# A change to a kernel

A Trainium2 kernel in Tile. Each change is traced through the code before it is run; then its result is given, and at the end why.

## The inputs

From the reference program:

~~~python
D_MODEL = 1024
BATCH = 1
SEQ = 256
DEPTH = 2
GRID_W = 64
CTX_LEN = 256
EPS = 1e-6
NEG_INF = -1e30
POOL_GROUPS = 4
POOL_GROUP_DIM = 128
POOL_DIM = POOL_GROUPS * POOL_GROUP_DIM
POOL_WINDOWS = (2, 4, 8, 16)
HEAD_DIM = 64
N_HEADS = 8
N_KV_HEADS = 2
GQA_GROUP = N_HEADS // N_KV_HEADS
Q_DIM = N_HEADS * HEAD_DIM
KV_DIM = N_KV_HEADS * HEAD_DIM
AB_IN_DIM = POOL_DIM + Q_DIM + 2 * KV_DIM
AB_OUT_DIM = POOL_DIM + Q_DIM
WINDOW = 128
BLOCK = 128
ROPE_THETA = 10000.0
GDN_HEADS = 8
GDN_HEAD_DIM = 128
GDN_DIM = GDN_HEADS * GDN_HEAD_DIM
CONV_K = 5
CHUNK = 64
GDN_IN_DIM = 4 * GDN_DIM + 4 * GDN_HEADS
D_FF = 2816
N_EXPERTS = 8
TOP_K = 2
D_EXPERT = 3584
kernel_name = 'hybrid_pool_swa_gdn_moe_dit'
_drawn_inputs = setup_inputs
def setup_inputs(seed: int = 0) -> dict:
    key = jax.random.key(seed)
    ks = jax.random.split(key, 40)
    f32 = jnp.float32
    D = D_MODEL
    def nrm(i, shape, scale):
        return jax.random.normal(ks[i], shape, f32) * scale
    def gain(i, n):
        return 1.0 + 0.05 * jax.random.normal(ks[i], (n,), f32)
    dt = jnp.exp(jax.random.uniform(ks[27], (2, GDN_HEADS), f32, minval=math.log(1e-3), maxval=math.log(1e-1)))
    dt_bias = dt + jnp.log(-jnp.expm1(-dt))
    return {
        'x': nrm(0, (BATCH, SEQ, D), 1.0),
        'c': nrm(1, (BATCH, D), 1.0),
        'ctx': nrm(2, (BATCH, CTX_LEN, D), 1.0),
        'c_ctx': nrm(3, (D,), 1.0),
        'l0_mod_w': nrm(4, (D, 6 * D), 0.5 * D ** -0.5),
        'l0_mod_b': nrm(5, (6 * D,), 0.02),
        'l0_mix_pre': gain(6, D),
        'l0_mix_post': gain(7, D),
        'l0_ffn_pre': gain(8, D),
        'l0_ffn_post': gain(9, D),
        'l0_w_in': nrm(10, (D, AB_IN_DIM), D ** -0.5),
        'l0_pool_w': nrm(11, (POOL_GROUPS, POOL_GROUP_DIM, POOL_GROUP_DIM), POOL_GROUP_DIM ** -0.5),
        'l0_pool_scale': gain(12, POOL_DIM),
        'l0_sinks': nrm(13, (N_HEADS,), 0.5),
        'l0_w_out': nrm(14, (AB_OUT_DIM, D), AB_OUT_DIM ** -0.5),
        'l0_ffn_w1': nrm(15, (D, D_FF), D ** -0.5),
        'l0_ffn_w3': nrm(16, (D, D_FF), D ** -0.5),
        'l0_ffn_w2': nrm(17, (D_FF, D), D_FF ** -0.5),
        'l1_mod_w': nrm(18, (D, 6 * D), 0.5 * D ** -0.5),
        'l1_mod_b': nrm(19, (6 * D,), 0.02),
        'l1_mix_pre': gain(20, D),
        'l1_mix_post': gain(21, D),
        'l1_ffn_pre': gain(22, D),
        'l1_ffn_post': gain(23, D),
        'l1_w_in': nrm(24, (D, GDN_IN_DIM), D ** -0.5),
        'l1_conv_w': nrm(25, (CONV_K, 3 * GDN_DIM), CONV_K ** -0.5),
        'l1_a_log': jnp.log(jax.random.uniform(ks[26], (2, GDN_HEADS), f32, minval=1.0, maxval=16.0)),
        'l1_dt_bias': dt_bias,
        'l1_out_norm': gain(28, GDN_HEAD_DIM),
        'l1_w_out': nrm(29, (GDN_DIM, D), GDN_DIM ** -0.5),
        'l1_router': nrm(30, (D, N_EXPERTS), D ** -0.5),
        'l1_moe_w1': nrm(31, (N_EXPERTS, D, D_EXPERT), D ** -0.5),
        'l1_moe_w3': nrm(32, (N_EXPERTS, D, D_EXPERT), D ** -0.5),
        'l1_moe_w2': nrm(33, (N_EXPERTS, D_EXPERT, D), D_EXPERT ** -0.5),
    }
def setup_inputs(seed=0):
    import zlib
    import numpy as np
    out = dict(_drawn_inputs(seed))
    spreads = {}
    factors = {'l0_sinks': 8.0, 'l1_mix_post': 2.87, 'l1_ffn_post': 4.36, 'l1_out_norm': 2.668}
    for name, (base, spread) in spreads.items():
        noise = np.random.default_rng([zlib.crc32(name.encode()), seed]).standard_normal(out[name].shape)
        drawn = base * np.exp(spread * noise) if base else spread * noise
        out[name] = jnp.asarray(drawn.astype(out[name].dtype))
    for name, factor in factors.items():
        out[name] = (out[name] * factor).astype(out[name].dtype)
    return out
~~~

## The kernel

This version passes the check below. Parts that the changes do not touch are left out, as marked.

~~~python
import math
from contextlib import ExitStack
import numpy as np
import concourse.bass as bass
import concourse.tile as tile
from concourse import mybir
from concourse._compat import with_exitstack
F32 = mybir.dt.float32
F32R = mybir.dt.float32r
I32 = mybir.dt.int32
BF16 = mybir.dt.bfloat16
AF = mybir.ActivationFunctionType
OP = mybir.AluOpType
AX = mybir.AxisListType
P = 128
D = 1024
KD = D // P
SEQ = 256
# ... lines 19 to 22 left out
NE = 8
FE = 3584
NCH = FE // 512
HD = 128
NH = 8
BIG = 1e30
CAP = 128
SMALL = 64
NSM = 4
NLEAD = 3
NW = 28
NU = 10
# ... lines 35 to 46 left out
_CONST_COLS = {}
def _constants():
# ... lines 49 to 65 left out
    cols, at = [], 0
# ... lines 67 to 72 left out
def _mixer_constants():
# ... lines 74 to 76 left out
    pos = [(t // 64).astype(np.float32), (t % 64).astype(np.float32)]
# ... lines 78 to 99 left out
def _layout(i):
# ... lines 101 to 127 left out
    for h0 in range(0, NH, 2):
        for c in (1, 2, 0, 3):
            for h in (h0, h0 + 1):
                at = c * NH * HD + h * HD
# ... lines 132 to 147 left out
class Ctx:
    pass
@with_exitstack
def trunk(ctx, tc, I, out, dbg=None, stop=None):
    nc = tc.nc
    dbg = dbg or {}
    V, S, G, TE = nc.vector, nc.scalar, nc.gpsimd, nc.tensor
# ... lines 155 to 157 left out
    wp = ctx.enter_context(tc.tile_pool(name="wp", bufs=3))
# ... lines 159 to 161 left out
    def psA():
        return pa.tile([P, 512], F32, tag="A", name="psA")
    def psB():
        return pb.tile([P, 512], F32, tag="B", name="psB")
    def f(ap):
        return ap.bitcast(F32)
# ... lines 168 to 174 left out
    def C(name):
        at, n = _CONST_COLS[name]
        return cst[:, at:at + n]
    ident = C("ident")
# ... lines 179 to 199 left out
    def load(src, pool=None):
# ... lines 201 to 203 left out
    def split_w(src, n=1024):
        both_ = wp.tile([P, 2, n], F32R, tag="w", name="w")
        hi, lo = both_[:, 0], both_[:, 1]
        S.activation(hi, src, AF.Copy)
        V.tensor_sub(lo, src, f(hi))
        return hi, lo
    def mm3w(ps, ah, al, bh, bl, start, stop):
        TE.matmul(ps, ah, bh, start=start, stop=False)
        TE.matmul(ps, al, bh, start=False, stop=False)
        TE.matmul(ps, ah, bl, start=False, stop=stop)
    def mm3(ps, ah, al, bh, bl, start, stop):
        TE.matmul(ps, ah, bh, start=start, stop=False)
        TE.matmul(ps, ah, bl, start=False, stop=False)
        TE.matmul(ps, al, bh, start=False, stop=stop)
# ... lines 218 to 226 left out
        S.activation(r, ss, AF.Ln, bias=eps, scale=scale)
        S.activation(r, r, AF.Exp, scale=-0.5)
# ... lines 229 to 242 left out
    def to_hT(xns, r, ab, ps_of, name):
        A, B = ab
        both_ = hp.tile([P, KD, 2, SEQ], F32R, tag="hx", name=name + "x")
# ... lines 246 to 265 left out
    def post_begin(ps, grow, ss, w2, junk_of=None):
        junk = (junk_of or w2)()
        S.activation(junk, ps, AF.Square, accum_out=ss)
# ... lines 269 to 286 left out
    hp = ctx.enter_context(tc.tile_pool(name="hp", bufs=2))
# ... lines 288 to 292 left out
    S.activation(ce, cT, AF.Exp, scale=-1.0)
    V.tensor_scalar(ce, ce, 1.0, None, op0=OP.add)
# ... lines 295 to 302 left out
    def hT_tiles(n=T):
        hi, lo = [], []
        for i in range(2):
            both_ = hp.tile([P, 2, KD // 2, n], F32R, tag="hx", name="hh")
# ... lines 307 to 331 left out
    gq = gqs.enter_context(tc.tile_pool(name="gq", bufs=2))
# ... lines 333 to 339 left out
    for t in range(4):
        src = I["x"] if t < 2 else I["ctx"]
# ... lines 342 to 353 left out
    def mod_begin(l, j, load=load, raws=None):
        vec = j // 2
        raws = raws or mod_load(l, j, load)
        ps = psB()
# ... lines 358 to 369 left out
    def mod_end(begun_):
        l, j, pt = begun_
        vec, half = j // 2, j % 2
        if vec in (2, 5):
            post = w2()
            src = I[l + "_post"][vec // 3:vec // 3 + 1, half * 512:(half + 1) * 512]
# ... lines 376 to 383 left out
        else:
# ... lines 385 to 391 left out
            if vec in (1, 4):
# ... lines 393 to 395 left out
                ks = slice(half * 4, (half + 1) * 4)
# ... lines 397 to 416 left out
    with ExitStack() as mx:
# ... lines 418 to 577 left out
        def read(qt):
# ... lines 579 to 582 left out
            for kt in range(nt):
# ... lines 584 to 595 left out
                at = (k0 // P + kt) * P
# ... lines 597 to 669 left out
    def ffn(half, acc_of, up_of, load, fill=lambda s: None):
        hi, hilo = hid["f", half][0], wide["f", half]
        acc = {}
        def up(s):
            g_ = w2()
            for b in range(2):
                raw = load(I["ffn13"][2 * s + b])
                hs = w2()
                for i in range(2):
                    ps2 = up_of()
                    wh, wl = split_w(raw[:, i * 1024:(i + 1) * 1024])
                    for k in range(KD):
                        c = slice(k * P, (k + 1) * P)
                        if k < KD - 1:
                            TE.matmul(ps2, wh[:, c], hilo[:, k], start=k == 0, stop=False)
                        TE.matmul(ps2[:, 0:SEQ], wl[:, c], hi[:, k], start=False, stop=False)
                        if k == KD - 1:
                            TE.matmul(ps2, wh[:, c], hilo[:, k], start=False, stop=True)
                    h_ = hs[:, i * SEQ:(i + 1) * SEQ]
                    S.activation(h_, ps2[:, SEQ:], AF.Copy)
                    V.tensor_add(h_, h_, ps2[:, 0:SEQ])
                ps = hs
                gs = g_[:, b * SEQ:(b + 1) * SEQ]
                sg = w2()[:, :SEQ]
                if half:
                    S.activation(sg, ps[:, :SEQ], AF.Silu)
                else:
                    S.activation(sg, ps[:, :SEQ], AF.Tanh, scale=0.5)
                    V.scalar_tensor_tensor(sg, sg, 1.0, ps[:, :SEQ], op0=OP.add, op1=OP.mult)
                V.tensor_mul(gs, sg, ps[:, SEQ:])
                yield True
            gh = gq.tile([P, 512], F32R, tag="gh", name="gh")
            gl = gq.tile([P, 512], F32R, tag="gl", name="gl")
            if half:
                S.activation(gh, g_, AF.Copy)
                V.tensor_sub(gl, g_, f(gh))
            else:
                S.activation(gh, g_, AF.Copy, scale=0.5)
                V.scalar_tensor_tensor(gl, g_, 0.5, f(gh), op0=OP.mult, op1=OP.subtract)
            parts.append((gh, gl))
        def down(s):
            raw = load(I["ffn2"][s])
            gh, gl = parts.pop(0)
            if not acc:
                for t in range(2):
                    for n in range(2):
                        acc[t, n] = acc_of()
            for q in range(2):
                fb = 2 * s + q
                wh, wl = split_w(raw[:, q * 1024:(q + 1) * 1024])
                for t in range(2):
                    for n in range(2):
                        tt = slice(q * SEQ + t * P, q * SEQ + (t + 1) * P)
                        c = slice(n * 512, (n + 1) * 512)
                        mm3w(acc[t, n], gh[:, tt], gl[:, tt], wh[:, c], wl[:, c], fb == 0, fb == FFB - 1)
            yield True
# ... lines 726 to 746 left out
    for _ in to_hT([xnf[2], xnf[3]], 1, AB["l0", 1], psB, "f"):
# ... lines 748 to 772 left out
        for g_ in gens:
            yield from g_
    flow((ffn(1, psA, psB, slab0, fill), 1))
    down = ffn(0, psB, psA, load)
    flow((stream_hT(1, psA), 1), (down, R0), lead=True)
    l0.close()
    l1 = ExitStack()
    lp = l1.enter_context(tc.tile_pool(name="lp", bufs=1, reuse_waits="tile", side="right"))
    up = l1.enter_context(tc.tile_pool(name="up", bufs=NU, reuse_waits="tile", side="right"))
    xp = l1.enter_context(tc.tile_pool(name="xp", bufs=NP, reuse_waits="tile", side="right"))
# ... lines 783 to 786 left out
    def u2():
        return up.tile([P, 512], F32, tag="u2", name="u2")
# ... lines 789 to 799 left out
    V.tensor_scalar(onorm, onorm, 0.5, None, op0=OP.mult)
# ... lines 801 to 813 left out
    def col(i):
        return slice(i * P, (i + 1) * P)
    def decays(half):
        jh, jl = hid["j", half]
        ps = psA()
# ... lines 819 to 824 left out
        ps = psA()
# ... lines 826 to 838 left out
        S.activation(sgn, sgn, AF.Exp, scale=-1.0)
        S.activation(sgn, sgn, AF.Ln, bias=1.0)
# ... lines 841 to 847 left out
        ps = psA()
# ... lines 849 to 867 left out
    def blocks(p_, c, half, ps_of):
        jh, jl = hid["j", half]
        raw = load(I["w_qkvz"][p_, c])
        ps = ps_of()
        for h in range(2):
            wh, wl = split_w(raw[:, h * 1024:(h + 1) * 1024])
# ... lines 874 to 878 left out
        for ps in blocks(p_, c, half, ps_of):
# ... lines 880 to 892 left out
        S.activation(th, o, AF.Tanh, scale=0.5)
        V.scalar_tensor_tensor(o, th, 1.0, o, op0=OP.add, op1=OP.mult)
        ps = ps_of()
# ... lines 896 to 906 left out
    def turned(src, ps_of, dst):
        ps = ps_of()
# ... lines 909 to 912 left out
    def staggered(gens, lag):
        active, at = [], 0
# ... lines 915 to 971 left out
        ps = psA()
# ... lines 973 to 978 left out
    def scores(u):
        g = decay[u.half]
        h0 = 2 * u.p
        u.P, u.QK = [], []
        for t in range(2):
# ... lines 984 to 992 left out
            def masked(dst, op):
                for d in range(2):
                    sg = 1 - 2 * d
# ... lines 996 to 1006 left out
            kk = psA()
# ... lines 1008 to 1011 left out
    def read_scores(u):
        for t in range(2):
            kk = psA()
# ... lines 1015 to 1019 left out
    def eliminate(us):
# ... lines 1021 to 1032 left out
        Y = w2()
# ... lines 1034 to 1052 left out
    def inverse(u, t):
        Pt = u.P[t].rearrange("p (s i) -> p s i", s=4)
        Ye = u2()
        for d in range(2):
            src = u.Y[t][d]
            src = (src[:, :, ::-1] if d == 0 else src)[:, :, None, :].to_broadcast([P, 2, 8, 16])
# ... lines 1059 to 1063 left out
        ps = psA()
# ... lines 1065 to 1069 left out
        ps = mm_heads(lambda i: Po[:, col(i)], lambda i: X[:, col(i)])
# ... lines 1071 to 1079 left out
        ps = psA()
# ... lines 1081 to 1088 left out
        ps = psA()
# ... lines 1090 to 1096 left out
        ps = psA()
# ... lines 1098 to 1105 left out
    def scan(u):
# ... lines 1107 to 1113 left out
        for step in range(2):
# ... lines 1115 to 1128 left out
            last = lat and step == 1
# ... lines 1130 to 1136 left out
            if lat:
# ... lines 1138 to 1142 left out
                for d in range(2):
                    ot = u.o[:, 256 * tt[d]:256 * tt[d] + 256]
                    src = ps5[:, 256 * d:256 * d + 256]
# ... lines 1146 to 1149 left out
                    for h in range(2):
                        V.scalar_tensor_tensor(ot[:, col(h)], ps4[:, col(2 * d + h)], g.eg[:, d, tt[d], h0 + h:h0 + h + 1],
                                               ot[:, col(h)], op0=OP.mult, op1=OP.add)
            if not last:
                if step == 0:
                    ps = psA()
                    for i in range(4):
                        TE.transpose(ps[:, col(i)], u.kT[:, col(i)], ident)
                    kr = u2()
                    S.activation(kr, ps, AF.Copy)
                ps3 = mm_heads(lambda i: kr[:, ht(*tile_(i))], lambda i: vs[:, col(i)])
                sn = w2()
                if st is None:
                    S.activation(sn, ps3, AF.Copy)
                else:
                    for i in range(4):
                        h, t = tile_(i)
                        V.scalar_tensor_tensor(sn[:, col(i)], st[:, col(i)], g.cd[:, i // 2, t, h0 + h:h0 + h + 1],
                                               ps3[:, col(i)], op0=OP.mult, op1=OP.add)
# ... lines 1169 to 1172 left out
    def gated(u):
# ... lines 1174 to 1179 left out
        if not yhl:
            both_ = hp.tile([P, 2, KD, SEQ], F32R, tag="hx", name="yh")
            yhl.extend(both_[:, i] for i in range(2))
        yh, yl = yhl
        yield True
        on = u2()
        ps = psA()
        for t in range(2):
            for h in range(2):
                i = 2 * t + h
                S.activation(on[:, col(i)], u.o[:, col(i)], AF.Copy, scale=ss[:, i:i + 1])
                TE.transpose(ps[:, ht(h, t)], on[:, col(i)], ident)
        y = u2()
        V.scalar_tensor_tensor(y, ps, onorm, u.gate, op0=OP.mult, op1=OP.mult)
# ... lines 1194 to 1197 left out
    def front(us, cond):
        yield from until(cond)
        for u in us:
            yield from until(lambda: u.kT is not None)
            yield from scores(u)
        yield from eliminate(us)
        for u in us:
            u.step = 1
    def back(us):
        a, b = us
        yield from until(lambda: a.step and b.step)
        def inv(u):
            u.T = {}
            u.step = 2
            yield from both(inverse(u, 0), inverse(u, 1))
            u.step = 3
        def rest(u):
            yield from until(lambda: u.vr is not None)
            if u.half == 0:
                yield from until(lambda: u.qT is not None)
                yield from read_scores(u)
            yield from scan(u)
            u.step = 4
            if u.half == 0:
                yield from until(lambda: u.gate is not None)
                yield from gated(u)
            u.step = 5
        yield from inv(a)
        yield from both(inv(b), rest(a))
        yield from rest(b)
    def quad(i, half):
        us = []
        for p_ in (2 * i, 2 * i + 1):
            u = Ctx()
            u.p, u.half = p_, half
            u.kT = u.vr = u.qT = u.gate = None
            u.step = 0
            u.home = dict(k=w2, P=w2, QK=w2)
            us.append(u)
# ... lines 1237 to 1243 left out
    def pipe(gens):
        yield from staggered(gens, LAG)
        ended.append(True)
# ... lines 1247 to 1250 left out
    for u in r0:
        u.may_start = u.may_go = lambda: 0 in decay
        u.may_end = lambda: r0[0].step >= W0
    for u in q0:
        u.home = dict(k=w2, P=x2, QK=w2)
    r1[0].home = dict(k=g2("gh"), P=g2("gl"), QK=x2)
    r1[1].home = dict(k=g2("gh"), P=x2, QK=x2 if NP > 5 else w2)
    for u in r1:
        u.may_start = lambda: q1[1].step >= W1
        u.may_go = lambda: r0[0].step >= W2
        u.may_end = lambda: r1[0].step >= W3
    parts = [project(us, us[0].half, psB if us[0].half == 0 else psA) for us in (q0, q1, r0, r1)]
    todo = []
    for part in ORDER.split():
        at = 2 * "kvqg".index(part[0])
        todo += parts[int(part[1])][at:at + 2]
    acc = {}
    A1, B1 = AB["l1", 1]
    def turned_logits(ps, src, first, last):
        tr = psA()
        for j in range(4):
            TE.transpose(tr[:, col(j)], src[:, col(j)], ident)
# ... lines 1273 to 1275 left out
        for j in range(4):
            TE.matmul(ps[:, 0:NE], T_[:, col(j)], rgain[:, (0 if first else 4) + j, :], start=first and j == 0,
                      stop=last and j == 3)
    def old_logits():
        V.tensor_mul(rgain, router, A1[:, :, 0:1].to_broadcast([P, KD, NE]))
        ps = psA()
        for k in range(KD):
            TE.matmul(ps[:, 0:NE], B1[:, k, 0:1].to_broadcast([P, P]), router[:, k, :], start=k == 0, stop=k == KD - 1)
        V.tensor_copy(rshift, ps[:, 0:NE])
        yield True
        for t in range(2):
            ps = psB()
            for n in range(2):
                for _ in turned_logits(ps, xt[t][:, n * 512:(n + 1) * 512], n == 0, n == 1):
                    pass
                yield True
            V.tensor_copy(lgold[:, t], ps[:, 0:NE])
    def output():
        yield from gates()
        yield from old_logits()
        yield from until(lambda: ended)
        for t in range(2):
            for n in range(2):
                acc[t, n] = psB()
        for s in range(4):
            yield from until(lambda: (r0 + r1)[s].step >= 5)
            raw = load(I["w_out1"][s])
            w = [split_w(raw[:, q * 1024:(q + 1) * 1024]) for q in range(2)]
            def product(t, n, q):
                k = 2 * s + q
                c = slice(n * 512, (n + 1) * 512)
                mm3w(acc[t, n], yhl[0][:, k, col(t)], yhl[1][:, k, col(t)], w[q][0][:, c], w[q][1][:, c],
# ... lines 1308 to 1320 left out
    flow((after(front(q0, lambda: True), back(q0), back(q1), back(r0), back(r1)), lambda: (RC, RC2)[0 in decay]),
         (after(decays(1), front(q1, lambda: q0[0].step >= F0), front(r0, lambda: q1[0].step >= F1),
                front(r1, lambda: r0[0].step >= F2)), lambda: (RF, RF2)[0 in decay]),
         (pipe(todo), lambda: (RP, RP2)[0 in decay]),
         (after(down, stream_hT(0, psB), decays(0)), RD),
         (after(until(lambda: 0 in decay and r0[0].step >= M0), output()), RO))
    l1.close()
    gqs.close()
    if stop == "l1":
        wk.close()
        return
    rw2 = ctx.enter_context(tc.tile_pool(name="rw2", bufs=NR, reuse_waits="tile", side="right"))
    turn = [0]
    spare = {}
    def slab(src):
        turn[0] += 1
        if turn[0] in spare:
            t = spare[turn[0]]()
            nc.sync.dma_start(t, src)
            return t
        return load(src, rw2)
    def split_slab(src):
        hi = rawp.tile([P, 2048], F32R, tag="raw", name="whi")
        lo = wp.tile([P, 2048], F32R, tag="w", name="wlo")
        S.activation(hi, src, AF.Copy)
        V.tensor_sub(lo, src, f(hi))
        return hi, lo
    raw2 = hp.tile([P, 2, 2048], F32, tag="hx", name="raw")
    for j, tag in enumerate(("hh", "hl")):
        spare[1 + j] = lambda j=j: raw2[:, j]
        spare[NR + 3 + j] = lambda tag=tag: mo.tile([P, 2048], F32, tag=tag, name="raw")
    region = ExitStack()
    region.enter_context(tc.manual_schedule(engines={mybir.EngineType.DVE, mybir.EngineType.Activation,
                                                     mybir.EngineType.PE}))
    raws0 = [slab(I[n][0, 0, 0]) for n in ("moe1", "moe3")]
    ready = [split_w(raws0[0][:, 0:1024])]
    grow = rows["l1", 2, 0]
    y = [Ctx(), Ctx()]
    def gained(t, n):
        S.activation(y[t].junk[n], acc[t, n], AF.Square, accum_out=y[t].ss[:, n:n + 1])
# ... lines 1361 to 1367 left out
        V.scalar_tensor_tensor(xs, y[t].tmp[n], y[t].r2, xs, op0=OP.mult, op1=OP.add)
# ... lines 1369 to 1371 left out
    for t in range(2):
# ... lines 1373 to 1376 left out
        y[t].lg = psB()
        y[t].turned = [turned_logits(y[t].lg, y[t].tmp[n], n == 0, n == 1) for n in range(2)]
# ... lines 1379 to 1382 left out
    for n in range(2):
        next(a.turned[n])
    next(a.turned[0], None)
# ... lines 1386 to 1390 left out
    ready.append(split_w(raws0[1][:, 0:1024]))
    next(b.turned[0])
    next(a.turned[1], None)
    next(b.turned[1])
    squares(0)
    for n in range(2):
        next(b.turned[n], None)
# ... lines 1398 to 1401 left out
    wk.close()
    mo = ctx.enter_context(tc.tile_pool(name="mo", bufs=1, reuse_waits="tile"))
    tm = ctx.enter_context(tc.tile_pool(name="tm", bufs=4, reuse_waits="tile"))
    def m2():
        return tm.tile([P, 512], F32, tag="m2", name="m2")
    lg = mo.tile([P, 2, NE], F32, name="lg")
    yacc = []
    xnh = mo.tile([P, 2, D], F32R, name="xnh")
    xnl = mo.tile([P, 2, D], F32R, name="xnl")
    def normed(t):
        for n in range(2):
            s = slice(n * 512, (n + 1) * 512)
            xn = m2()
            V.tensor_scalar(xn, xt[t][:, s], y[t].r3, None, op0=OP.mult)
            S.activation(xnh[:, t, s], xn, AF.Copy)
            y[t].xn = getattr(y[t], "xn", []) + [xn]
    def lows(t, n):
        s = slice(n * 512, (n + 1) * 512)
# ... lines 1420 to 1425 left out
    rank = mo.tile([P, 2, NE], F32, name="rank")
    picked = mo.tile([P, 2, NE], BF16, name="picked")
    def ranks(t):
        hf = mo.tile([P, SEQ], F32, tag="hf", name="hf", bufs=2)
        more, same = (hf[:, i * NE * NE:(i + 1) * NE * NE].rearrange("p (e j) -> p e j", e=NE) for i in range(2))
        other = lg[:, t, None, :].to_broadcast([P, NE, NE])
        mine = lg[:, t, :, None].to_broadcast([P, NE, NE])
        V.tensor_tensor(same, other, mine, op=OP.is_equal)
        V.tensor_tensor(more, other, mine, op=OP.is_gt)
# ... lines 1435 to 1448 left out
    ps = psB()
# ... lines 1450 to 1454 left out
    pos = mo.tile([P, 2, NE], F32, name="pos")
    V.scalar_tensor_tensor(pos, picked, -4096.0, ps[:, 0:2 * NE].rearrange("p (t e) -> p t e", t=2),
                           op0=OP.mult, op1=OP.add)
    most = mo.tile([P, 1], F32, name="most")
    dump("pos", pos)
    iota = C("iota")
    comb = mo.tile([P, 2, NE], F32, name="comb")
    most_i = mo.tile([P, 1], I32, name="most_i")
    totals = ps
    def gains():
        ohs = []
        for r in range(2):
            oh_ = mo.tile([P, 2, NE], F32, name=f"oh{r}")
            V.tensor_scalar(oh_, rank, float(r), None, op0=OP.is_equal)
            ohs.append(oh_)
        v0 = mo.tile([P, 2], F32, name="v0")
        V.tensor_reduce(v0, lg, axis=AX.X, op=OP.max)
        V.tensor_mul(lg, lg, ohs[1])
        e2 = mo.tile([P, 2], F32, name="e2")
        V.tensor_reduce(e2, lg, axis=AX.X, op=OP.add)
        V.tensor_sub(e2, e2, v0)
        S.activation(e2, e2, AF.Exp)
        g1 = mo.tile([P, 2], F32, name="g1")
        V.tensor_scalar(g1, e2, 1.0, None, op0=OP.add)
        V.reciprocal(g1, g1)
        V.tensor_mul(e2, e2, g1)
        V.tensor_mul(comb, ohs[0], g1[:, :, None].to_broadcast([P, 2, NE]))
        V.tensor_mul(ohs[1], ohs[1], e2[:, :, None].to_broadcast([P, 2, NE]))
        V.tensor_add(comb, comb, ohs[1])
        dump("comb", comb)
    nq = NE - 1
    perm = mo.tile([P, nq, nq], F32, name="perm")
    over = mo.tile([P, NE], F32, name="over")
    index = mo.tile([P, nq], I32, name="index")
    pos_s = mo.tile([P, 2, nq], F32, name="pos_s")
    comb_s = mo.tile([P, 2, nq], F32, name="comb_s")
    fold = mo.tile([P, SMALL], F32, name="fold")
    def square(tile_):
        return tile_[:, :nq * nq].rearrange("p (a b) -> p a b", a=nq)
    def sort():
        key = mo.tile([P, SEQ], F32, tag="hf", name="hf", bufs=2)
        tmp = mo.tile([P, SEQ], F32, tag="hf", name="hf", bufs=2)
        numbers = iota[:, 1:NE]
        keys, ranks_ = key[:, 0:nq], key[:, NE:NE + nq]
        V.scalar_tensor_tensor(keys, totals[:, 2 * NE + 1:3 * NE], float(NE), numbers, op0=OP.mult, op1=OP.add)
        V.tensor_tensor(square(tmp), keys[:, None, :].to_broadcast([P, nq, nq]),
                        keys[:, :, None].to_broadcast([P, nq, nq]), op=OP.is_lt)
        V.tensor_reduce(ranks_, square(tmp), axis=AX.X, op=OP.add)
        V.tensor_tensor(perm, ranks_[:, None, :].to_broadcast([P, nq, nq]),
                        iota[:, 0:nq, None].to_broadcast([P, nq, nq]), op=OP.is_equal)
        V.tensor_mul(square(tmp), perm, numbers[:, None, :].to_broadcast([P, nq, nq]))
        V.tensor_reduce(key[:, 2 * NE:2 * NE + nq], square(tmp), axis=AX.X, op=OP.add)
        V.tensor_copy(index, key[:, 2 * NE:2 * NE + nq])
        for src, dst in ((pos, pos_s), (comb, comb_s)):
            for t in range(2):
                V.tensor_mul(square(tmp), perm, src[:, t, None, 1:NE].to_broadcast([P, nq, nq]))
                V.tensor_reduce(dst[:, t], square(tmp), axis=AX.X, op=OP.add)
        V.tensor_scalar(over[:, 0:1], eps, 0.0, None, op0=OP.mult)
        V.tensor_scalar(over[:, 1:NE], ranks_, float(NSM), float(CAP - SMALL), op0=OP.is_lt, op1=OP.mult)
        V.tensor_add(key[:, 4 * NE:5 * NE], over, totals[:, 2 * NE:3 * NE])
        V.tensor_reduce(most, key[:, 4 * NE:5 * NE], axis=AX.X, op=OP.max)
        V.tensor_copy(most_i, most)
        V.tensor_add(fold, ident[:, 0:SMALL], ident[:, SMALL:2 * SMALL])
    def gathered(k, rhs, n, dst):
        ps = psA()
        for xn in (xnh, xnl):
# ... lines 1521 to 1545 stand in the diff
    def route_small(x):
        oh = mo.tile([P, 2, NSM, 2, SMALL], F32R, name="ohs")
        for e in range(NSM):
            for t in range(2):
                V.tensor_scalar(oh[:, t, e], iota[:, None, 0:SMALL].to_broadcast([P, 2, SMALL]), -4096.0,
# ... lines 1551 to 1656 stand in the diff
            if not yacc:
                yacc_ = mo.tile([P, 2, D], F32, tag="hh", name="yacc")
                yacc.extend(yacc_[:, t] for t in range(2))
            for n in range(2):
                s = slice(n * 512, (n + 1) * 512)
                S.activation(yh_[:, s], y[n], AF.Copy)
                V.tensor_sub(yl_[:, s], y[n], f(yh_[:, s]))
            yield
            for t in range(2):
                for n in range(2):
                    s = slice(n * 512, (n + 1) * 512)
# ... lines 1668 to 1684 stand in the diff
    region.close()
    expert(lambda n, c, s: I[n][0, c, s], large[0], lambda t: comb[:, t, 0:1], True)
    small = []
    oTs = mo.tile([P, NSM, 2, P], F32R, name="oTs")
    xs_ = hp.tile([P, KD, NSM, P], F32R, tag="hx", name="xs")
    def sorted_experts():
        for at in range(nq):
            number = nc.values_load(index[0:1, at:at + 1], engines=[mybir.EngineType.SP], min_val=1, max_val=NE - 1)
            def w(n, c, s, number=number):
                return I[n][bass.ds(number, 1), c, s].rearrange("o p f -> (o p) f")
            if at < NSM:
                into = Ctx()
                into.small = True
                into.x = lambda k, at=at: xs_[:, k, at, :]
                into.oT = lambda t, at=at: oTs[:, at, t]
                small.append(into)
            else:
                into = large[at - NSM + 1]
            expert(w, into, lambda t, at=at: comb_s[:, t, at:at + 1])
    def units():
        for c in range(NLEAD):
            yield large[0], c
        ls = [(i, c) for i in range(NE - NSM) for c in range(NCH)][NLEAD:]
        for i in range(NSM):
            for c in range(NCH):
                yield small[i], c
# ... lines 1711 to 1761 stand in the diff
            one = mo.tile([P, 2, 2], F32, name="one")
            for t in range(2):
                V.scalar_tensor_tensor(one[:, t, 0:1], pos[:, t, bass.ds(e, 1)], -float(CAP), over[:, bass.ds(e, 1)],
                                       op0=OP.add, op1=OP.add)
            V.tensor_copy(one[:, :, 1:2], comb[:, :, bass.ds(e, 1)])
            into = Ctx()
            into.small = False
            x_ = hp.tile([P, 2, KD, 2, P], F32R, tag="hx", name="xl")
            into.x = x_[:, 0]
            for _ in route_large(into, lambda t: one[:, t, 0:1]):
                pass
# ... lines 1773 to 1782 stand in the diff
    halves = [(t, n, slice(n * 512, (n + 1) * 512)) for t in range(2) for n in range(2)]
    tmps = [post_begin(yacc[t][:, s], rows["l1", 5, 0][n], sss[t][:, n:n + 1], m2, psA) for t, n, s in halves]
    rs = [rstd_of_two(ss) for ss in sss]
    for (t, n, s), tmp in zip(halves, tmps):
        V.scalar_tensor_tensor(xt[t][:, s], tmp, rs[t], xt[t][:, s], op0=OP.mult, op1=OP.add)
        nc.sync.dma_start(out[0, t * P:(t + 1) * P, s], xt[t][:, s])
def kernel(**inputs):
    import concourse.bacc as _bacc
    from concourse.bass_utils import run_bass_kernel_spmd as _run
    nc = _bacc.Bacc("TRN2", target_bir_lowering=False, num_devices=1)
    arrays = _layout(inputs)
    arrays["consts"] = _CONSTS
    arrays["mixc"] = _MIXC
    aps = {n: nc.dram_tensor("in_" + n, a.shape, mybir.dt.from_np(a.dtype), kind="ExternalInput").ap()
           for n, a in arrays.items()}
    out = nc.dram_tensor("out", (1, SEQ, D), F32, kind="ExternalOutput").ap()
    with tile.TileContext(nc) as tc:
        trunk(tc, aps, out)
    r = _run(nc, [{"in_" + n: a for n, a in arrays.items()}], core_ids=[0])
    return r.results[0]["out"]
~~~

## The check

Each version is built for the chip and then run in the instruction-level simulator with its race detector on. The run must end, and the outputs must be finite and agree with the reference within bounds. A version can fail by a data race, a semaphore race, a deadlock, NaN or inf, wrong values, a read of memory that it has not written, or a refusal by the build. The simulator fills memory that was never written with NaN and refuses most reads of bytes that still belong to an earlier tile. Tile gives a tile its slot at its first write; tiles of one tag take their slots in the order in which the code first writes them, while other ready work may be reordered; a deadlock over slots is found when the kernel is built. The race detector takes semaphore waits and drains, with what follows from them, as order. Queue order serves between TensorE's matmuls and transposes, except in the row-tile case below; on another engine it does not order a compute instruction's write after an earlier compute instruction's read, whatever the distance. It also counts as data races, when nothing orders them, two engines on one PSUM bank and 32-partition quadrant, reads included; two matmuls from different row tiles of one tiling mode into one bank and quadrant; and two Pool instructions in which different Q7 cores both read or both write the same 16 partitions, the cores being counted from each operand's start partition. A wait on an engine's compute instruction covers its earlier compute instructions. Most reads of SBUF or PSUM bytes last written under another tensor's name are refused, padding included.

## Change 1, to the kernel above

~~~diff
--- before.py
+++ after.py
@@ -1521,25 +1521,29 @@
             for t in range(2):
                 TE.matmul(ps[:, :SEQ], xn[:, t, k * P:(k + 1) * P], rhs[t], start=xn is xnh and t == 0,
                           stop=xn is xnl and t == 1)
+        yield
         hf = mo.tile([P, SEQ], F32, tag="hf", name="hf", bufs=2)
         S.activation(hf[:, :n], ps[:, :n], AF.Identity, bias=B1[:, k, 0:1], scale=A1[:, k, 0:1])
         hi, lo = dst
         src = hf[:, :n] if n == P else hf[:, :n].rearrange("p (e s) -> p e s", e=NSM)
         S.activation(hi, src, AF.Copy)
         V.tensor_sub(lo, src, f(hi))
-    def route_large(into, place):
+    def route_large(into, place, at_once=False):
         oh = mo.tile([P, 2, P], F32R, tag="oh", name="oh")
         for t in range(2):
             V.tensor_scalar(oh[:, t], iota, -4096.0, place(t), op0=OP.add, op1=OP.is_equal)
         yield
         for k in range(KD):
-            gathered(k, [oh[:, t, None, :].to_broadcast([P, 2, P]) for t in range(2)], P,
-                     (into.x[:, k, 0, :], into.x[:, k, 1, :]))
-            if k % 2:
+            for _ in gathered(k, [oh[:, t, None, :].to_broadcast([P, 2, P]) for t in range(2)], P,
+                              (into.x[:, k, 0, :], into.x[:, k, 1, :])):
+                if not at_once:
+                    yield
+            if at_once and k % 2:
                 yield
         ps = psA()
         for t in range(2):
             TE.transpose(ps[:, col(t)], f(oh[:, t]), ident)
+        yield
         oT = mo.tile([P, 2, P], F32R, tag="oT", name="oT", bufs=2)
         S.activation(oT.rearrange("p t s -> p (t s)"), ps[:, :SEQ], AF.Copy)
         into.oT = lambda t: oT[:, t]
@@ -1551,106 +1555,88 @@
                                 pos_s[:, t, e:e + 1], op0=OP.add, op1=OP.is_equal)
         yield
         for k in range(KD):
-            gathered(k, [oh[:, t, :, 0, :] for t in range(2)], SEQ, (x[:, k, :, 0:SMALL], x[:, k, :, SMALL:]))
-            if k % 2:
-                yield
+            yield from gathered(k, [oh[:, t, :, 0, :] for t in range(2)], SEQ,
+                                (x[:, k, :, 0:SMALL], x[:, k, :, SMALL:]))
         for h in range(2):
             ps = psA()
             for i in range(4):
                 TE.transpose(ps[:, col(i)], f(oh[:, i % 2, 2 * h + i // 2].rearrange("p a s -> p (a s)")), ident)
+            yield
             S.activation(oTs[:, 2 * h:2 * h + 2].rearrange("p e t s -> p (e t s)"), ps, AF.Copy)
-    pending = []
-    def later(*work):
-        for g_ in pending[:]:
-            g_()
-        pending[:] = work
     def expert(w, into, gain, first=False):
         y = []
         small_ = into.small
-        def up(c, ahead=None, raws=None, between=None):
-            h1, h3 = psA(), psA()
-            def high(ps, wh, k, s):
-                if small_:
-                    TE.matmul(ps, into.x(k), wh[:, s], start=k == 0, stop=False)
-                else:
-                    TE.matmul(ps, into.x[:, k, 0, :], wh[:, s], start=k == 0, stop=False)
-                    TE.matmul(ps, into.x[:, k, 1, :], wh[:, s], start=False, stop=False)
-            def low(ps, wl, k, s):
-                TE.matmul(ps, into.x(k) if small_ else into.x[:, k, 0, :], wl[:, s], start=False, stop=k == KD - 1)
-            for kh in range(2):
-                if kh and between:
-                    between()
-                if raws and not kh:
-                    for q in range(2):
-                        next(ahead, None)
-                        for raw_, ps in zip(raws, (h1, h3)):
-                            wh, wl = ready.pop(0) if ready else split_w(raw_[:, q * 1024:(q + 1) * 1024])
-                            for kk in range(2):
-                                s = slice(kk * 512, (kk + 1) * 512)
-                                high(ps, wh, 2 * q + kk, s)
-                                low(ps, wl, 2 * q + kk, s)
-                    next(ahead, None)
-                    next(ahead, None)
-                    continue
-                for name, ps in (("moe1", h1), ("moe3", h3)):
-                    wh, wl = split_slab(slab(w(name, c, kh)))
-                    ks = [(4 * kh + i, slice(i * 512, (i + 1) * 512)) for i in range(4)]
+        def ups(u):
+            u.h = []
+            def part(name, kh, i):
+                ks = [(4 * kh + b, slice(b * 512, (b + 1) * 512)) for b in range(4)]
+                def high(wh, ks=ks):
+                    if not u.h:
+                        u.h.extend([psA(), psA()])
                     for k, s in ks:
-                        high(ps, wh, k, s)
-                    def lows_(ps=ps, wl=wl, ks=ks):
-                        for k, s in ks:
-                            low(ps, wl, k, s)
-                    later(lows_)
-            def hidden():
-                if small_:
-                    into.sg = [m2(), m2()]
-                    S.activation(into.sg[0], h1, AF.Copy)
-                    S.activation(into.sg[1], h3, AF.Copy)
-                else:
-                    into.sg = m2()
-                    S.activation(into.sg, h1, AF.Silu)
-                    V.tensor_mul(into.sg, into.sg, h3)
-            pending.append(hidden)
-        def turn_(sg, final=False):
-            ps = psA()
-            gh = (tm if final else mo).tile([P, 512], F32R, tag="m2" if final else "gh", name="gh")
+                        if small_:
+                            TE.matmul(u.h[i], into.x(k), wh[:, s], start=k == 0, stop=False)
+                        else:
+                            TE.matmul(u.h[i], into.x[:, k, 0, :], wh[:, s], start=k == 0, stop=False)
+                            TE.matmul(u.h[i], into.x[:, k, 1, :], wh[:, s], start=False, stop=False)
+                def low(wl, ks=ks):
+                    for k, s in ks:
+                        TE.matmul(u.h[i], into.x(k) if small_ else into.x[:, k, 0, :], wl[:, s], start=False,
+                                  stop=k == KD - 1)
+                return (name, u.c, kh), high, low, ks
+            return [part(name, kh, i) for kh in range(2) for i, name in enumerate(("moe1", "moe3"))]
+        def hidden1(u):
+            u.sg = m2()
+            S.activation(u.sg, u.h[0], AF.Copy if small_ else AF.Silu)
+        def hidden3(u):
             if small_:
-                for i in range(2):
+                u.sg3 = m2()
+                S.activation(u.sg3, u.h[1], AF.Copy)
+            else:
+                V.tensor_mul(u.sg, u.sg, u.h[1])
+        def turned_(u):
+            u.ps = psA()
+            if small_:
+                for i, src in enumerate((u.sg, u.sg3)):
                     for b in range(4):
                         at = (4 * i + b) * SMALL
-                        TE.matmul(ps[:, at:at + SMALL], sg[i][:, col(b)], fold, start=True, stop=True)
-                g = m2()
-                S.activation(g[:, 0:256], ps[:, 0:256], AF.Silu)
-                V.tensor_mul(g[:, 256:], g[:, 0:256], ps[:, 256:])
-                g4 = g[:, 256:].rearrange("p (b s) -> p b s", b=4)
-                gv = gh.rearrange("p (b i s) -> p b i s", b=4, i=2)
+                        TE.matmul(u.ps[:, at:at + SMALL], src[:, col(b)], fold, start=True, stop=True)
+            else:
+                for b in range(4):
+                    TE.transpose(u.ps[:, col(b)], u.sg[:, col(b)], ident)
+        def gates1(u):
+            if small_:
+                u.g = m2()
+                S.activation(u.g[:, 0:256], u.ps[:, 0:256], AF.Silu)
+                V.tensor_mul(u.g[:, 256:], u.g[:, 0:256], u.ps[:, 256:])
+            else:
+                u.gh = mo.tile([P, 512], F32R, tag="gh", name="gh")
+                u.gl = mo.tile([P, 512], F32R, tag="gl", name="gl")
+                S.activation(u.gh, u.ps, AF.Copy)
+                V.tensor_sub(u.gl, u.ps, f(u.gh))
+        def gates2(u):
+            if small_:
+                u.gh = mo.tile([P, 512], F32R, tag="gh", name="gh")
+                g4 = u.g[:, 256:].rearrange("p (b s) -> p b s", b=4)
+                gv = u.gh.rearrange("p (b i s) -> p b i s", b=4, i=2)
                 S.activation(gv[:, :, 0, :], g4, AF.Copy)
                 V.tensor_sub(gv[:, :, 1, :], g4, f(gv[:, :, 0, :]))
-                return gh, None
-            for b in range(4):
-                TE.transpose(ps[:, col(b)], sg[:, col(b)], ident)
-            gl = mo.tile([P, 512], F32R, tag="gl", name="gl")
-            S.activation(gh, ps, AF.Copy)
-            V.tensor_sub(gl, ps, f(gh))
-            return gh, gl
-        def down(c, ghl, between=None):
-            gh, gl = ghl
-            if not y:
-                y.extend([psB(), psB()])
-            for fh_ in range(2):
-                if fh_ and between:
-                    between()
-                wh, wl = split_slab(slab(w("moe2", c, fh_)))
+        def downs(u):
+            def part(fh_):
                 parts_ = [(2 * fh_ + q, n, slice(q * 1024 + n * 512, q * 1024 + (n + 1) * 512))
                           for q in range(2) for n in range(2)]
-                for b, n, s in parts_:
-                    TE.matmul(y[n], gh[:, col(b)], wh[:, s], start=c == 0 and b == 0, stop=False)
-                    if not small_:
-                        TE.matmul(y[n], gl[:, col(b)], wh[:, s], start=False, stop=False)
-                def lows_(wl=wl, parts_=parts_):
+                def high(wh):
+                    if not y:
+                        y.extend([psB(), psB()])
                     for b, n, s in parts_:
-                        TE.matmul(y[n], gh[:, col(b)], wl[:, s], start=False, stop=c == NCH - 1 and b == 3)
-                later(lows_)
+                        TE.matmul(y[n], u.gh[:, col(b)], wh[:, s], start=u.c == 0 and b == 0, stop=False)
+                        if not small_:
+                            TE.matmul(y[n], u.gl[:, col(b)], wh[:, s], start=False, stop=False)
+                def low(wl):
+                    for b, n, s in parts_:
+                        TE.matmul(y[n], u.gh[:, col(b)], wl[:, s], start=False, stop=u.c == NCH - 1 and b == 3)
+                return ("moe2", u.c, fh_), high, low, None
+            return [part(fh_) for fh_ in range(2)]
         def finish():
             yhl_ = mo.tile([P, 2, D], F32R, tag="hl", name="yhl_")
             yh_, yl_ = yhl_[:, 0], yhl_[:, 1]
@@ -1668,17 +1654,19 @@
                     ps = psA()
                     TE.matmul(ps, into.oT(t), yh_[:, s], start=True, stop=False)
                     TE.matmul(ps, into.oT(t), yl_[:, s], start=False, stop=True)
+                    yield
                     if first:
                         V.tensor_scalar(yacc[t][:, s], ps, gain(t), None, op0=OP.mult)
                     else:
                         V.scalar_tensor_tensor(yacc[t][:, s], ps, gain(t), yacc[t][:, s], op0=OP.mult, op1=OP.add)
-        into.up, into.turn, into.down, into.finish = up, turn_, down, finish
+        into.w, into.ups, into.downs, into.finish = w, ups, downs, finish
+        into.hidden1, into.hidden3, into.turned, into.gates1, into.gates2 = hidden1, hidden3, turned_, gates1, gates2
         return into
     xl_ = hp.tile([P, 2, KD, 2, P], F32R, tag="hx", name="xl")
     large = [Ctx() for _ in range(NE - NSM)]
     for i, into in enumerate(large):
         into.small, into.x = False, xl_[:, i % 2]
-    ahead = route_large(large[0], lambda t: pos[:, t, 0:1])
+    ahead = route_large(large[0], lambda t: pos[:, t, 0:1], True)
     next(ahead)
     for t, n in ((1, 0), (0, 1), (1, 1)):
         lows(t, n)
@@ -1711,51 +1699,102 @@
                 if ls:
                     j, c_ = ls.pop(0)
                     yield large[j], c_
-    last = None
-    ending, aheads = [], []
-    count = NE * NCH
-    def begin_end(into):
-        ending.append(into.finish())
-        next(ending[0])
-    for n, (into, c) in enumerate(units()):
-        if n == 0:
-            into.up(c, ahead, raws0)
-            later()
-            for _ in ahead:
-                pass
-            gains()
-            sort()
-            aheads = [route_small(xs_)]
-            next(aheads[0])
-        else:
-            got = []
-            into.up(c, between=lambda: got.append(last.turn(last.sg)))
-            if n == count - 1:
-                last.down(last.c, got.pop(), lambda: got.append(into.turn(into.sg, True)))
+    def delayed(gen):
+        yield
+        yield from gen
+    def fetch(into, part):
+        return split_slab(slab(into.w(*part[0])))
+    u = Ctx()
+    u.into, u.c = large[0], 0
+    parts_ = large[0].ups(u)
+    for q in range(2):
+        next(ahead, None)
+        for i in range(2):
+            wh, wl = ready.pop(0) if ready else split_w(raws0[i][:, q * 1024:(q + 1) * 1024])
+            for kk in range(2):
+                both_ = [(2 * q + kk, slice(kk * 512, (kk + 1) * 512))]
+                parts_[i][1](wh, both_)
+                parts_[i][2](wl, both_)
+    for _ in ahead:
+        pass
+    for part in parts_[2:]:
+        wh, wl = fetch(large[0], part)
+        part[1](wh)
+        part[2](wl)
+    gains()
+    sort()
+    large[0].hidden1(u)
+    large[0].hidden3(u)
+    sorted_experts()
+    chunks = [u]
+    for into, c in list(units())[1:]:
+        u = Ctx()
+        u.into, u.c = into, c
+        chunks.append(u)
+    region = ExitStack()
+    region.enter_context(tc.manual_schedule(engines={mybir.EngineType.DVE, mybir.EngineType.Activation,
+                                                     mybir.EngineType.PE}))
+    steps = []
+    count = len(chunks)
+    def step(u, part, *then):
+        steps.append((u.into, part, list(then)))
+    for n in range(1, count + 1):
+        before = chunks[n - 1]
+        b_ = before.into
+        if n < count:
+            u = chunks[n]
+            for at, part in enumerate(u.into.ups(u)):
+                step(u, part, *{0: [("pe", b_.turned, before)], 1: [("post", b_.gates1, before)],
+                                2: [("post", b_.gates2, before)], 3: []}[at])
+        for at, part in enumerate(b_.downs(before)):
+            if n < count:
+                step(before, part, ("post", (u.into.hidden1, u.into.hidden3)[at], u))
             else:
-                last.down(last.c, got[0])
-            if ending:
-                next(ending.pop(), None)
-            if last.c == NCH - 1:
-                pending.append(lambda last=last: begin_end(last))
-        if n == 1:
-            sorted_experts()
-        if into in large and c == 0 and into is not large[-1]:
-            i = large.index(into) + 1
-            aheads.append(route_large(large[i], lambda t, i=i: pos_s[:, t, NSM + i - 1:NSM + i]))
-        for _ in range(3 if n < 3 else 1):
-            if n and aheads:
+                step(before, part)
+            if n == count - 1 and at == 1:
+                last = chunks[-1]
+                steps[-1][2].append(("post", lambda u_: [g_(u_) for g_ in (u_.into.turned, u_.into.gates1, u_.into.gates2)],
+                                     last))
+        if before.c == NCH - 1:
+            steps[-1][2].append(("end", before.into.finish, None))
+    aheads = [route_small(xs_)] + [route_large(large[i], lambda t, i=i: pos_s[:, t, NSM + i - 1:NSM + i])
+                                   for i in range(1, len(large))]
+    free = {1: 0}
+    for i in range(2, len(large)):
+        free[i] = max(at for at, (into, part, _) in enumerate(steps) if into is large[i - 2] and part[3])
+    ending = []
+    split = [fetch(*steps[at][:2]) for at in range(2)]
+    low_ = None
+    for at, (into, part, then) in enumerate(steps):
+        wh, wl = split.pop(0)
+        part[1](wh)
+        if low_:
+            low_()
+        low_ = lambda part=part, wl=wl: part[2](wl)
+        for what, g_, u in then:
+            if what == "pe":
+                g_(u)
+        if at + 2 < len(steps):
+            split.append(fetch(*steps[at + 2][:2]))
+        for what, g_, u in then:
+            if what == "post":
+                g_(u)
+        if ending:
+            if next(ending[0], 0) == 0:
+                ending.pop(0)
+        if aheads:
+            i = len(large) - len(aheads)
+            if i == 0 or at > free[i] + 2:
                 if next(aheads[0], 0) == 0:
                     aheads.pop(0)
-        last = into
-        last.c = c
-    last.down(last.c, got[0])
-    later()
+        for what, g_, u in then:
+            if what == "end":
+                ending.append(delayed(g_()))
+    low_()
     while ending:
-        for _ in ending.pop():
+        for _ in ending.pop(0):
             pass
-    for _ in last.finish():
-        pass
+    region.close()
     n_most = nc.values_load(most_i[0:1, 0:1], min_val=0, max_val=SEQ + CAP - SMALL)
     with tc.If(n_most > CAP):
         with tc.For_i(0, NE) as e:
@@ -1773,10 +1812,18 @@
             expert(lambda n, c, s: I[n][bass.ds(e, 1), c, s].rearrange("o p f -> (o p) f"), into,
                    lambda t: one[:, t, 1:2])
             for c in range(NCH):
-                into.up(c)
-                later()
-                into.down(c, into.turn(into.sg))
-                later()
+                u = Ctx()
+                u.into, u.c = into, c
+                for part in into.ups(u):
+                    wh, wl = fetch(into, part)
+                    part[1](wh)
+                    part[2](wl)
+                for g_ in (into.hidden1, into.hidden3, into.turned, into.gates1, into.gates2):
+                    g_(u)
+                for part in into.downs(u):
+                    wh, wl = fetch(into, part)
+                    part[1](wh)
+                    part[2](wl)
             for _ in into.finish():
                 pass
     sss = [sp.tile([P, 2], F32, tag="ss2", name="ss2") for t in range(2)]
~~~

### Trace

1. Hunks in order.
 - `gathered`: becomes a generator, with a `yield` between its matmuls into `psA` and the "hf" evacuation.
 - `route_large`, `route_small`: forward those yields; `at_once` keeps two blocks per trip for the first route.
 - `expert`: `up/turn_/down` and `pending/later` become `ups`, `hidden1`, `hidden3`, `turned_`, `gates1`, `gates2`, `downs`. Tags touched: psA, psB, "m2", "gh", "gl".
 - `finish`: a yield between its matmuls and its DVE evacuation.
 - Driver: a list `steps`, weights fetched two ahead, each `low` delayed one step, all under a second `manual_schedule` on DVE, Activation and PE.
 - Overflow loop: rewritten in straight order.

2. Names and start-up. `sorted_experts()` runs before `list(units())`, so `small` has its 4 entries. `small` and `large` units total 4·7 + 4·7 = 56 = `count`. The closures bind `part`, `wl`, `i` and `ks` by default or by call. `part[3]` is a non-empty list only for up parts, so `free[2]` and `free[3]` are maxima over existing steps. A generator that yields returns None, and `next(..., 0) == 0` is true only at its end. Nothing here stops the build in Python.

3. Does `xs_` get written before the first small expert reads it? `route_small` yields once after `oh`, 8 times for k and twice for h: 11 yields, so 12 calls finish it, at steps 0 to 11. n=1 and n=2 are the remaining leading chunks of `large[0]` and take steps 0 to 11. n=3, the first small unit, begins at step 12, after the last call. Closed, exactly in time.

4. The weight slots: "w" has 3 (`tc.tile_pool(name="wp", bufs=3)`). In step `at` the order is `part[1](wh)`, then `low_()` for step at-1, then `fetch` for at+2. Live "w" tiles after `low_` are those of at, at+1 and at+2. The slot that `fetch` takes was last read by `low_` of at-1, earlier on PE. That closes for a middle step. The depth of `rawp` is set in lines left out.

5. PSUM A, taken as 4 slots for the sake of a trace, since its depth is left out. At a first up step, h1 (1) and at most the previous gathered tile (1) and the last `finish` tile (1) are live when `turned_` asks for its slot, at most the fourth: h3 is first written in the next step. A gathered or `finish` tile held there is freed by that same step's `finish` evacuation on DVE or the "hf" Identity on Activation. Those come after `fetch`, whose `tensor_sub` needs only `low_` of at-1, which precedes `turned_` on PE. No ring appears. After that, `gates1` at step 1 frees the turned tile.

6. "gh" has one slot: `mo` is made with `bufs=1`, and `gates1`/`gates2` call `mo.tile([P, 512], F32R, tag="gh", name="gh")` with no `bufs`. Who reads the former "gh" last? For ordinary n: the downs of chunk n-2 are the last two steps of n-1; the `low` of the second is run in step 0 of n, and the new "gh" is written in the post of step 1 (large) or step 2 (small). PE has its readers queued before anything that needs the new tile. Ordinary trips are sound.

7. The last trip differs. At n = 55 = `count - 1`, after the second down of `chunks[54]`, the code appends `("post", lambda u_: [g_(u_) for g_ in (u_.into.turned, u_.into.gates1, u_.into.gates2)], last)`. So the last chunk's "gh" is written in the post of that very step. Call it step L (the downs of chunk 54, `at == 1`).

8. Which unit is it? After 3 leading units `ls` holds 25 entries; the printed loop pops one after a small unit, and there are 28 small units, so chunks 54 and 55 are expected to be small. The middle of `units` is all but shown; if they were large, `gates1` would take the same single "gh" slot, and the argument is unchanged.

9. Trace step L. PE: `high` of L reads the gh of chunk 54. `low_()` run here is that of L-1. Then `low_` is set to the `low` of L, unissued, which still has to read gh of chunk 54: `TE.matmul(y[n], u.gh[:, col(b)], wl[:, s], ...)`. Post: `hidden3`, `turned_` (PE into psA), `gates1` into "m2", `gates2` asks for "gh". Its first write, `S.activation(gv[:, :, 0, :], g4, AF.Copy)`, must wait until the old tile's every reader is done, including the `low` of L.

10. Trace step L+1 (n = 56, first down of chunk 55). `part[1](wh)` comes first: `TE.matmul(y[n], u.gh[:, col(b)], wh[:, s], ...)` with the new gh, which waits for `gates2` on Activation and DVE. Only after it does the loop run `if low_: low_()`, the `low` of L. Ring: PE `high` of L+1 waits on Activation's `gates2` copy; that waits for the slot of gh(54); that is freed by `low` of L, which stands behind `high` of L+1 on PE.

11. Could PE take `low` of L first? PE is among the engines of `manual_schedule`, so the traced order is its order. Besides, if both chunks belong to one expert (small[3], c = 5 and 6), both write the same `y[n]` banks in that order. The Trainium skill's TensorE page says that matmuls start and complete in program order; only weight loads are pulled ahead, so the hardware offers no way out either.

12. Is there another slot? The removed `turn_` had `(tm if final else mo).tile(..., tag="m2" if final else "gh", ...)`, and was called with `True` only for the last unit; that put this one gh in a 4-slot pool. The new `gates1` and `gates2` know no such case. The line that would open the ring is gone.

13. The rest, briefly. `finish` evacuates each psA tile before it writes the next. The overflow loop runs each `low` at once after its `high`, so its gh readers precede the next `gates1`. The engines chosen are legal: PSUM is read by Activation and DVE only.

14. Weighing. The ring of steps 9 and 10 is met on every schedule and needs no data, so the build should find it while placing slots. No earlier certain fault was seen; the depths left out could only add to it. The forecast is a deadlock over the single "gh" slot at the last chunk.

Verdict before the run: it deadlocks (chance of passing: 4 in 100).

### Result

The version deadlocked.

~~~text
DeadlockException: Deadlock detected!
Tile gh_17181 (needed by I-17182, InstActivation from kernel.py::1622) is waiting for a slot of tag 'gh' (without tag= or offset=, a tile's tag is its name) of pool 'mo' (bufs=1); all of that tag's slots are held by gh_17120.
If the tiles on a line above must be live at the same time, raise bufs= for their tag or give some of them another tag.
  line 1846, in kernel: with tile.TileContext(nc) as tc:
~~~

## Trying a fix

Steps 9, 10 and 12 already found this. `gh_17181` is the last chunk's gate tile, wanted by the Activation copy in `gates2`; `gh_17120`, chunk 54's, holds the one slot of `mo`. The repair gives the last small chunk the separate `tm` slot that `turn_(..., True)` gave it.

~~~diff
--- before.py
+++ after.py
@@ -1617,5 +1617,6 @@
         def gates2(u):
             if small_:
-                u.gh = mo.tile([P, 512], F32R, tag="gh", name="gh")
+                final = u is chunks[-1]
+                u.gh = (tm if final else mo).tile([P, 512], F32R, tag="m2" if final else "gh", name="gh")
                 g4 = u.g[:, 256:].rearrange("p (b s) -> p b s", b=4)
                 gv = u.gh.rearrange("p (b i s) -> p b i s", b=4, i=2)
~~~

The last `gates2` no longer waits for the delayed `low` of chunk 54, so the ring opens. Tag "m2" then holds at most `sg`, `sg3`, `g` and the new `gh`: four tiles in four slots, with chunk 54's tiles already read. The units end with a small chunk, so `gates1` needs no such case. The main risk is another deadlock or race that this one hid, in the PSUM or `rawp` slots whose depths are left out. Chance of passing: 80 in 100.

The patched version passed the check.

The run confirms that the build places every slot and that the check passes; the patched version was not run on a chip. The patch cures the fault: the last gate tile gets separate space and each delayed `low` keeps its place. It gives up no overlap and no part of the change; it spends the fourth "m2" slot. The large branch of `gates1` would need the same only if a large chunk came last.

## Why change 1 failed

The rule that decides the case is that a tile of a one-slot tag takes its slot at its first write, after the old tile's last reader. An in-order engine must therefore not queue a read of the new tile ahead of that reader. The change breaks this through `bufs=1`, the last chunk's `gates2` in the post of step L, the order of `part[1](wh)` and `low_()` in the loop, and `manual_schedule`, which keeps the traced order.

Before the change, `turn_` with `(tm if final else mo)` took the last tile out of the one-slot tag.

On a chip. The build stops while the instructions are being ordered, so no program exists and nothing reaches a chip.

The trace in hindsight. The forecast was right, and by the real cause: steps 9 and 10 decided it, with step 12 naming the lost line.

Step 3 counts the calls rightly and its order holds, but "exactly in time" fits only the end of the generator: `xs_` gets its last write in the tenth `next` call, at step 9, and the last `oTs` copy falls at step 11. Step 8 is false in "The middle of `units` is all but shown": the loop is printed whole. With 25 units in `ls` and 28 small ones, the last three chunks are `small[3]`, c = 4, 5 and 6, which settles the "if" in step 11.

Step 5 rested on an assumed four PSUM slots. The patched version keeps those lines and passes, so that doubt closes for the check.

To carry over. When a software pipeline delays a tile's last reader by one step, check the shortened tail: if a read of the next tile of a one-slot tag is queued ahead of that reader on the same engine, and that engine's order is fixed, as by `manual_schedule`, the slot deadlocks.
